# A change to a kernel

A Trainium2 kernel in Tile. Each change is traced through the code before it is run; then its result is given, and at the end why.

## The inputs

From the reference program:

~~~python
D_MODEL = 2048
BATCH = 1
SEQ = 256
DEPTH = 2
W_CONV = D_MODEL // 2
HEAD_DIM = 64
N_Q_HEADS = (D_MODEL // 2) // HEAD_DIM
N_KV_HEADS = N_Q_HEADS // 4
GQA_GROUP = N_Q_HEADS // N_KV_HEADS
W_ATT = N_Q_HEADS * HEAD_DIM
W_KV = N_KV_HEADS * HEAD_DIM
W_MIX = W_CONV + W_ATT
IN_SPLITS = [W_CONV, W_CONV, W_CONV, W_ATT, W_KV, W_KV, W_ATT]
W_IN = sum(IN_SPLITS)
CONV_WIDTH = 31
CONV_PAD = CONV_WIDTH // 2
WINDOW = 128
BLK = 128
NUM_BUCKETS = 32
MAX_DISTANCE = 128
PLE_DIM = 256
EPS = 1e-6
NEG = -1e30
DEPTH_2 = 1
D_MIX = D_MODEL
RWKV_HEAD = 64
RWKV_WIDTH = D_MIX // 2
RWKV_HEADS = RWKV_WIDTH // RWKV_HEAD
DECAY_LORA = 64
AAA_LORA = 64
GATE_LORA = 160
GN_EPS = 64e-5
QK_NOPE = 128
QK_ROPE = 64
V_HEAD = 128
MLA_WIDTH = D_MIX - RWKV_WIDTH
MLA_HEADS = MLA_WIDTH // V_HEAD
Q_LORA = 512
KV_LORA = 512
ROPE_THETA = 10000.0
Q_BLOCK = 128
D_FF = 5632
CONV_W = 3
NORM_EPS = 1e-6
NEG_INF = -1e30
D_IN = sum(IN_SPLITS_2)
_drawn_inputs = setup_inputs
def setup_inputs(seed=0):
    out = dict(first_inputs(seed))
    for name, value in second_inputs(seed + 1).items():
        if name != "x":
            out[name + "_2"] = value
    return out
def setup_inputs(seed=0):
    import zlib
    import numpy as np
    out = dict(_drawn_inputs(seed))
    spreads = {}
    factors = {'norm_g': 4.811,
     'conv_b': 3.686,
     'cln_g': 6.134,
     'cln_b': 7.198,
     'sink': 8.0,
     'pe_g': 3.612,
     'rwkv_w2_2': 32.399,
     'rwkv_k_k_2': 15.575,
     'rwkv_gn_w_2': 11.149,
     'rwkv_gn_b_2': 31.183,
     'mla_q_norm_g_2': 8.0,
     'mla_kv_norm_g_2': 5.586,
     'ffn_conv_b_2': 19.193,
     'rwkv_k_a_2': 3.38,
     'ffn_norm_g_2': 5.172}
    for name, (base, spread) in spreads.items():
        noise = np.random.default_rng([zlib.crc32(name.encode()), seed]).standard_normal(out[name].shape)
        drawn = base * np.exp(spread * noise) if base else spread * noise
        out[name] = jnp.asarray(drawn.astype(out[name].dtype))
    for name, factor in factors.items():
        out[name] = (out[name] * factor).astype(out[name].dtype)
    return out
~~~

## The kernel

This version passes the check below. Parts that the changes do not touch are left out, as marked.

~~~python
from contextlib import ExitStack
import numpy as np
import concourse.bass as bass
import concourse.tile as tile
from concourse import mybir
F32 = mybir.dt.float32
F32R = mybir.dt.float32r
I32 = mybir.dt.int32
AF = mybir.ActivationFunctionType
ALU = mybir.AluOpType
PSUM = bass.MemoryType.PSUM
DRAM = bass.MemoryType.DRAM
D = 2048
KD = D // 128
SEQ = 256
EPS = 1e-6
NEG = -1e30
NREL = 511
def _const_block():
    p = np.arange(128)
    f = np.arange(128)
    t = np.arange(64)
# ... lines 23 to 50 left out
_CB = _const_block()
# ... lines 52 to 55 left out
def _const_array():
    return np.ascontiguousarray(np.concatenate([v.astype(np.float32) for v in _CB.values()], axis=1))
# ... lines 58 to 72 left out
def bc(ap, n):
    p, x = ap.shape
    return ap.unsqueeze(1).to_broadcast([p, n, x])
class Kern:
    HP, RP = 1200, 6000
    def __init__(self, ctx, tc, A, out, dbg=None):
        self.ctx, self.tc, self.nc, self.A, self.out, self.dbg = ctx, tc, tc.nc, A, out, dbg
        pool = lambda name, bufs, **kw: ctx.enter_context(tc.tile_pool(name=name, bufs=bufs, **kw))
        self.cp = pool("cp", 1)
        self.xs = pool("xs", 8)
        self.wr = pool("wr", 4)
        self.wp = pool("wp", 3)
        self.pl = pool("pl", 3, space=PSUM)
        self.dr = pool("dr", 1, space=DRAM)
        self.uid = 0
        self.vcols = {}
    def nm(self, s):
        self.uid += 1
        return f"{s}_{self.uid}"
    def psum(self, kind, shape, name):
        if self.ph == "b" and kind == "tr":
            kind = "m"
        n = {"o": 1, "p": 1, "m": 1}.get(kind, 2)
        return self.ps.tile(shape, F32, tag=kind, bufs=n, name=self.nm(name))
    def behind(self, ins, other):
        self.tc.add_manual_dep(ins.ins, other.ins.name,
                               mybir.DependencyInfo(mybir.DependencyClass.NoSync, mybir.DependencyReason.DATA), reason="order")
    def dump(self, name, ap):
        if self.dbg and name in self.dbg:
            self.nc.sync.dma_start(self.dbg[name], ap)
    def dump_h(self, name):
        if self.dbg and name in self.dbg:
            for u in range(2):
                self.nc.sync.dma_start(self.dbg[name][:, 8 * u : 8 * u + 8, :], self.hT[u][:])
    def load_consts(self):
        nc, A = self.nc, self.A
        c = self.cp.tile([128, 256], F32, name="cblk")
        self.ident, self.ones = c[:, 0:128], c[:, 128:256]
        self.c = {"ident": self.ident, "ones": self.ones}
        with self.tc.high_priority(offset=20000):
            nc.sync.dma_start(self.ident, A["c_blk"][:, 0:128])
        nc.gpsimd.memset(self.ones, 1.0)
    def vec_cols(self, key, rows, pool=None, eng=None):
# ... lines 116 to 118 left out
        st = self.wk.tile([128, 128], F32, tag="vst", bufs=2, name=self.nm("vst"))
# ... lines 120 to 129 left out
        cols = (pool or self.cp).tile([128, n], F32, name=f"vc_{key}")
# ... lines 131 to 137 left out
    def rsqrt(self, in_ap, scale, eps, tag, pool=None, op1=ALU.add):
# ... lines 139 to 141 left out
        t = lambda s: self.w1.tile([p, n], F32, tag=f"rs{s}_{n}" + ("g" if tag == "rkg" else ""), name=self.nm("rs"))
        x, t1 = t("x"), t("t")
        y = pool.tile([p, n], F32, tag=tag, name=self.nm(tag))
# ... lines 145 to 153 left out
    def rs_cols(self, acc, scale, eps, tag, mul=None, pool=None):
# ... lines 155 to 161 left out
        if mul is not None:
            m = self.wk.tile([128, 2], F32, tag="rcm", name=self.nm("rcm"))
# ... lines 164 to 167 left out
    def bcast(self, rc, tag, pool=None):
        nc = self.nc
        if self.ph == "b":
            rx = self.wk.tile([128, 2, 128], F32, tag="ko", name=self.nm("rbx"))
        else:
            rx = self.w1.tile([128, 2, 128], F32, tag="rbx", name=self.nm("rbx"))
# ... lines 174 to 177 left out
        r = (pool or self.wk).tile([128, SEQ], F32, tag=tag, name=self.nm(tag))
        nc.scalar.copy(r[:], pt[:].rearrange("p b c -> p (b c)"))
        return r
    def slot(self, dt, name):
        return self.xs.tile([128, 8, SEQ], dt, tag="x8", name=self.nm(name))
    def new_split(self, n=2):
        return [self.slot(F32R, "xh") for _ in range(n)], [self.slot(F32R, "xl") for _ in range(n)]
    @staticmethod
    def at(T, k, n=None):
        t = T[k // 8]
        return t[:, k % 8, :] if n is None else t[:, k % 8 : k % 8 + n, :]
    def split_pair(self, S, kt, src):
        nc = self.nc
        h, l = self.at(S[0], kt, 2), self.at(S[1], kt, 2)
        nc.scalar.copy(h, src)
        nc.vector.tensor_tensor(l, src, h.bitcast(F32), ALU.subtract)
    def split_scaled(self, S, kt, src, g):
        nc = self.nc
        h, l = self.at(S[0], kt), self.at(S[1], kt)
        nc.scalar.activation(h, src, AF.Copy, scale=g)
        nc.vector.scalar_tensor_tensor(l, src, g, h.bitcast(F32), ALU.mult, ALU.subtract)
    def wsplit(self, src, shape):
        nc = self.nc
        hi = self.wp.tile(shape, F32R, tag="whi", name=self.nm("whi"))
        lo = self.wp.tile(shape, F32R, tag="wlo", name=self.nm("wlo"))
        nc.scalar.copy(hi[:], src)
        self.lo = nc.vector.tensor_tensor(lo[:], src, hi[:].bitcast(F32), ALU.subtract)
        return hi, lo
    def lin(self, w, row0, kts, c0, S, nt=2, tokens=False, pieces=None):
        nc = self.nc
        xh, xl = S
        ps = self.pl.tile([128, 2, SEQ], F32, tag="lin", name=self.nm("lin"))
        raws = []
        for b in range(0, len(kts), 4):
# ... lines 212 to 215 left out
            r = self.wr.tile([128, 4, 256], F32, tag="wraw", name=self.nm("wraw"))
            o = 0
            for p0, n in pieces or [(c0, nt * 128)]:
                src = w[row0 + ks[0] * 128 : row0 + (ks[-1] + 1) * 128, p0 : p0 + n]
                nc.sync.dma_start(r[:, : len(ks), o : o + n], src.rearrange("(k p) c -> p k c", p=128))
                o += n
            raws.append((r, ks))
            hp.__exit__(None, None, None)
        first, last = (0, kts[0]), (nt - 1, kts[-1])
# ... lines 225 to 240 left out
    def stat_new(self):
        if self.ph == "b":
            return {"n": 0, "acc": self.sqt()}
        return {"n": 0, "acc": self.wk.tile([128, 2, SEQ], F32, tag="acc", bufs=self.accb, name=self.nm("acc"))}
    def sqt(self):
        if self.ph == "b":
            return self.wk.tile([128, 2, SEQ], F32, tag="ko", name=self.nm("sq"))
        return self.w1.tile([128, 2, SEQ], F32, tag="sq", name=self.nm("sq"))
    def stat_add(self, st, src, scale_cols=None):
        nc = self.nc
        first = st["n"] == 0
        st["n"] += 1
        dst = st["acc"] if first else self.sqt()
        if scale_cols is None:
            nc.scalar.activation(dst[:], src, AF.Square)
        else:
            for t in range(2):
                nc.scalar.activation(dst[:, t, :], src[:, t, :], AF.Square, scale=scale_cols[t])
        if not first:
            nc.vector.tensor_tensor(st["acc"][:], st["acc"][:], dst[:], ALU.add)
    def load_x(self):
        nc, A = self.nc, self.A
        self.hT = [self.w1.tile([128, 8, SEQ], F32, name=f"hT{u}") for u in range(2)]
        x = A["x"][0]
        S = self.new_split()
# ... lines 266 to 268 left out
        sums = self.wk.tile([128, 2, 4], F32, tag="xsum", bufs=1, name="xsum")
# ... lines 270 to 274 left out
        for half, xr in enumerate(xrs):
            for pr in range(2):
                kt = half * 4 + pr * 2
                ps = self.psum(("tr", "sc")[pr], [128, 2, SEQ], "xt")
                for t in range(2):
                    for b in range(2):
# ... lines 281 to 287 left out
        for half, xr in enumerate(xrs):
            for b in range(2):
                sq = self.w1.tile([128, 2, SEQ], F32, tag="sq", name=self.nm("sq"))
                ins = nc.scalar.activation(sq[:].rearrange("p a c -> p (a c)"), xr[:, b, :], AF.Square, accum_out=sums[:, b, half : half + 1])
                self.behind(ins, last)
        rc = self.wk.tile([128, 2], F32, tag="rcm", name="rc0")
# ... lines 294 to 296 left out
    def bias_table(self):
        nc, A = self.nc, self.A
        rb = self.w1.tile([33, 16], F32, tag="rb", name="rb")
        oh = self.w1.tile([33, NREL], F32, tag="sq", name="oh")
# ... lines 301 to 303 left out
        ps = self.psum("o", [16, NREL], "bps")
        nc.tensor.matmul(ps[:], lhsT=rb[:], rhs=oh[:], start=True, stop=True)
        F = self.w1.tile([16, NREL], F32, tag="sg", name="bF")
        nc.vector.tensor_copy(F[:], ps[:])
        self.btab = self.dr.tile([16, 128, NREL], F32, name="btab")
        nc.gpsimd.dma_start(self.btab[:], F[:].unsqueeze(1).to_broadcast([16, 128, NREL]))
    def bias_src(self, h):
        flat = self.btab[h].rearrange("a b -> (a b)")
        n = 128 * (NREL - 1)
        return flat[127 : 127 + n].rearrange("(q c) -> q c", c=NREL - 1)[:, :384]
    def silu_pair(self, ps, r2, tag, bufs=2):
        nc = self.nc
        z = self.wk.tile([128, 2, SEQ], F32, tag=tag, bufs=bufs, name=self.nm("z"))
        nc.vector.tensor_tensor(z[:], ps[:], r2, ALU.mult)
        nc.scalar.activation(z[:], z[:], AF.Silu)
        return z
    def gated(self, pv, pg, r2, other):
        nc = self.nc
        sg = self.w1.tile([128, 2, SEQ], F32, tag="sg", name=self.nm("sg"))
        ap = self.wk.tile([128, 2, SEQ + 30], F32, tag="apad", bufs=4, name=self.nm("apad"))
# ... lines 324 to 333 left out
    def layer1(self, i, S, st):
# ... lines 335 to 343 left out
        cy = self.w1.tile([128, 8, SEQ], F32, tag="cy", name=self.nm("cy"))
        apads = []
        ps = []
        for j in range(8):
            ps.append(self.lin(w_in, 0, kall, (j % 2) * 1024 + j // 2 * 256, S))
            first = self.lo0
            if j % 2 == 0 and j > 0:
                apads.append(self.gated(*ps[j - 2 : j], r2, first))
                if (i, j) == (0, 2):
                    self.vectors(0)
        apads.append(self.gated(*ps[6:8], r2, None))
        V = self.v1[i]
        pk = self.lin(w_in, 0, kall, 4096, S)
        kT = self.w1.tile([128, 2, SEQ], F32, tag="sg", name=self.nm("kT"))
# ... lines 358 to 360 left out
        for h in range(2):
# ... lines 362 to 364 left out
            nc.scalar.copy(half(kl, 1 - h)[:, h], half(kl, h)[:, h].bitcast(F32))
        pv = self.lin(w_in, 0, kall, 4352, S, tokens=True)
        vd = self.w1.tile([128, 2, 4, 64], F32, tag="vd", name=self.nm("vd"))
        for b in range(2):
            nc.scalar.activation(vd[:, b].rearrange("p j c -> p (j c)"), pv[:, b, :], AF.Copy, scale=rc[:, b : b + 1])
        Y = self.new_split()
        tail = None
        for j in range(4):
            pq = self.lin(w_in, 0, kall, 3072 + j * 256, S)
            q = self.wk.tile([128, 2, SEQ], F32, tag="q", name=self.nm("q"))
            nc.vector.scalar_tensor_tensor(q[:], pq[:], 0.125, r2, ALU.mult, ALU.mult)
            qs = self.wk.tile([128, 4, SEQ], F32R, tag="qs", name=self.nm("qs"))
            qv = qs[:].rearrange("p (a b) c -> p b a c", b=2)
            for h in range(2):
                nc.scalar.copy(half(qv, h)[:, h], half(q, h))
                nc.vector.tensor_tensor(half(q, h), half(q, h), half(qv, h)[:, h].bitcast(F32), ALU.subtract)
                nc.scalar.copy(half(qv, 1 - h)[:, h], half(q, h))
            pb = self.lin(w_in, 0, kall, 4608 + j * 256, S, tokens=True)
            gz = self.wk.tile([128, 2, SEQ], F32, tag="gz", name=self.nm("gz"))
            for b in range(2):
                nc.scalar.activation(gz[:, b, :], pb[:, b, :], AF.Silu, scale=rc[:, b : b + 1])
            self.attend1(i, j, qs, vd, gz, Y)
            if j == 2:
                E = self.embed_new(i)
# ... lines 389 to 401 left out
        acc = self.wk.tile([128, 2, SEQ], F32, tag="acc", bufs=self.accb, name=self.nm("lnacc"))
        for c in range(0, 8, 2):
# ... lines 404 to 407 left out
            else:
                sq = self.w1.tile([128, 2, SEQ], F32, tag="sq", name=self.nm("sq"))
# ... lines 410 to 412 left out
        for j in range(4):
            pz = self.lin(w_in, 0, kall, 2048 + j * 256, S)
            zz = self.silu_pair(pz, r2, "s", 4)
            y = cy[:, 2 * j : 2 * j + 2, :]
            nc.vector.tensor_tensor(y, y, bc(rl[:], 2), ALU.mult)
# ... lines 418 to 433 left out
        X = self.new_split()
# ... lines 435 to 441 left out
        N = self.new_split()
        st2 = self.stat_new()
        gn = self.ng[i + 1]
        for j in range(8):
            ps = self.lin(A["w_pg"][i], 0, kall, j * 256, X)
            sg = self.w1.tile([128, 2, SEQ], F32, tag="sg", name=self.nm("sg"))
            nc.scalar.activation(sg[:], ps[:], AF.Sigmoid)
            e = self.wk.tile([128, 2, SEQ], F32, tag="q", name=self.nm("e"))
# ... lines 450 to 462 left out
    def attend1(self, i, j, q, vd, gz, Y):
        nc = self.nc
        sk = self.sink[i][:, 4 * j : 4 * j + 4]
        mx = self.wk.tile([128, 4, 2], F32, tag="mx", name=self.nm("mx"))
        den = self.wk.tile([128, 4, 2], F32, tag="den", name=self.nm("den"))
        ex = self.wk.tile([128, 4, 2], F32, tag="ex", name=self.nm("ex"))
        s4 = []
        for g in range(4):
            h = 4 * j + g
            bt = self.wk.tile([128, 384], F32, tag="bt", name=self.nm("bt"))
            nc.gpsimd.dma_start(bt[:], self.bias_src(h))
            ps = self.psum("sc", [128, 2, SEQ], "sc")
            for qb in range(2):
                for u in range(2):
                    nc.tensor.matmul(ps[:, qb, :], lhsT=q[:, g, qb * 128 : qb * 128 + 128], rhs=self.ks[u][:, j, :],
                                     start=(u == 0), stop=(u == 1))
            s = self.wk.tile([128, 2, SEQ], F32, tag="s", bufs=4, name=self.nm("s"))
            for qb in range(2):
                o = 128 * (1 - qb)
                nc.vector.tensor_tensor_reduce(s[:, qb, :], ps[:, qb, :], bt[:, o : o + SEQ], 1.0, sk[:, g : g + 1],
                                               ALU.add, ALU.max, mx[:, g, qb : qb + 1])
            s4.append(s)
        nc.vector.tensor_tensor(ex[:], sk.unsqueeze(2).to_broadcast([128, 4, 2]), mx[:], ALU.subtract)
        nc.vector.tensor_scalar(mx[:], mx[:], -1.0, None, ALU.mult)
# ... lines 487 to 494 left out
        for g in range(4):
# ... lines 496 to 500 left out
            pT = self.wk.tile([128, 2, SEQ], F32, tag="pT", name=self.nm("pT"))
# ... lines 502 to 506 left out
        on = self.wk.tile([128, 2, 4, 64], F32, tag="pT", name=self.nm("on"))
# ... lines 508 to 516 left out
    def embed_new(self, i):
        nc, A = self.nc, self.A
        pr = self.w1.tile([128, 2, 256], F32, tag="pr", name=self.nm("pr"))
        nc.gpsimd.dma_start(pr[:], A["p"][i, 0].rearrange("(b p) c -> p b c", p=128))
        ps = self.psum("tr", [128, 2, SEQ], "ppt")
        for t in range(2):
            for b in range(2):
                nc.tensor.transpose(ps[:, t, b * 128 : b * 128 + 128], pr[:, b, t * 128 : t * 128 + 128], self.ident)
        P = self.w1.tile([128, 4, SEQ], F32R, tag="pp", name=self.nm("pp"))
        nc.scalar.copy(P[:, 0:2, :], ps[:])
        nc.vector.tensor_tensor(P[:, 2:4, :], ps[:], P[:, 0:2, :].bitcast(F32), ALU.subtract)
        return {"P": P, "st": self.stat_new(), "tab": self.dr.tile([128, KD, SEQ], F32, name=f"etab{i}")}
    def embed_part(self, i, q, E):
# ... lines 530 to 532 left out
        for j in (2 * q, 2 * q + 1):
            pe = self.pl.tile([128, 2, SEQ], F32, tag="lin", name=self.nm("lin"))
# ... lines 535 to 537 left out
            ev = self.wk.tile([128, 2, SEQ], F32, tag="q", name=self.nm("ev"))
# ... lines 539 to 542 left out
    def embed_scale(self, E):
        return self.bcast(self.rs_cols(E["st"]["acc"], 1.0 / D, EPS, "rc")[:], "re", pool=self.w1)
    def shift_pair(self, ps, m, out):
        nc = self.nc
        n = ps.shape[1]
        pp = self.wk.tile([128, 2, SEQ + 1], F32, tag="pp", bufs=1, name=self.nm("pp"))
        nc.gpsimd.memset(pp[:, :, 0:1], 0.0)
        cur = pp[:, :n, 1 : SEQ + 1]
        nc.vector.tensor_tensor(cur, ps, bc(self.rr[:], n), ALU.mult)
        for t in range(n):
            nc.scalar.activation(out[t], pp[:, t, 1 : SEQ + 1], AF.Copy, scale=self.omu[:, m + t : m + t + 1])
            nc.vector.scalar_tensor_tensor(out[t], pp[:, t, 0:SEQ], self.mu[:, m + t : m + t + 1], out[t], ALU.mult, ALU.add)
    def t2(self, name, tag="t2"):
        return self.wk.tile([128, 2, SEQ], F32, tag=tag, bufs={"t2": 4, "kk": 2, "OT": 2}[tag], name=self.nm(name))
    def mixers(self, upto):
        nc, A = self.nc, self.A
        w = A["w_in_2"][0]
        kall = list(range(KD))
        X = self.X2
        v2 = lambda ap: ap.rearrange("(k p) -> k p", p=128)
        o1 = CB["dup"][0]
        cb = self.w1.tile([128, o1 - 256], F32, name="cblk2")
        nc.gpsimd.dma_start(cb[:], A["c_blk"][:, 256:o1])
        for k, (o, n) in CB.items():
            if 256 <= o < o1:
                self.c[k] = cb[:, o - 256 : o - 256 + n]
        self.kdr = [self.dr.tile([128, 3, 2, SEQ], F32, name=f"kdr{G}") for G in range(4)]
        self.ydr = self.dr.tile([128, 8, SEQ], F32, name="ydr")
        va = self.vb
        omka = self.cp.tile([128, 8], F32, name="omka")
        nc.vector.tensor_scalar(omka[:], va["ka"], -1.0, 1.0, ALU.mult, ALU.add)
        self.omka = omka
        self.mu = self.vcols["c"][:, 0:27]
        self.omu = self.w1.tile([128, 27], F32, name="omu")
        nc.vector.tensor_scalar(self.omu[:], self.mu, -1.0, 1.0, ALU.mult, ALU.add)
        ps = self.lin(w, 0, kall, 3072, X)
        hw = self.sqt()
        self.hwz = self.w1.tile([128, SEQ], F32, name="hwz")
        self.hg = self.w1.tile([128, 2, SEQ], F32, name="hg")
        self.shift_pair(ps[:], 24, [hw[:, 0, :], hw[:, 1, :]])
        nc.scalar.activation(self.hwz[0:64, :], hw[0:64, 0, :], AF.Tanh)
        nc.scalar.copy(self.hwz[64:128, :], hw[64:128, 0, :])
        nc.scalar.activation(self.hg[:, 0, :], hw[:, 1, :], AF.Sigmoid)
        ps = self.lin(w, 0, kall, None, X, nt=1, pieces=[(3296, 64), (4384, 64)])
        kpe = self.wk.tile([128, SEQ], F32, tag="r", bufs=1, name="kpe")
        self.shift_pair(ps[:, 0:1, :], 26, [kpe[:]])
        nc.gpsimd.memset(self.hg[0:32, 1, :], 0.0)
        nc.scalar.activation(self.hg[32:64, 1, :], kpe[32:64, :], AF.Sigmoid)
        self.bigs = self.make_bigs()
        self.lob, self.lo_ = (self.w1.tile([128, 16, 64], F32, name=n) for n in ("lob", "lo"))
        self.xoc = self.w1.tile([128, 8, 32], F32, name="xoc")
        MT, CQ = 1, 3
        for G in range(4):
            if G == CQ:
                self.mla_inputs(w, X)
            if G == MT:
                self.mla_tables(kpe)
            self.rkv_lin(G, w, X)
            with self.tc.high_priority(offset=self.RP):
                P = self.rwkv_prepare(G)
            if G > 0:
                with self.tc.high_priority(offset=self.RP):
                    self.rwkv_chunks(G - 1, last)
            last = P
        with self.tc.high_priority(offset=self.RP):
            self.rwkv_chunks(3, last)
        if CQ == 4:
            self.mla_inputs(w, X)
        cq, ck = self.cqk
        self.mla_s = self.slot(F32, "mla"), self.slot(F32, "mla")
        Ym = [self.slot(F32R, "yh")], [self.slot(F32R, "yl")]
        for hp in range(4):
            self.mla_pair(hp, cq, ck, Ym)
        wo = A["w_out_2"][0]
        Yr = [self.slot(F32R, "yh")], [self.slot(F32R, "yl")]
        h2 = [self.slot(F32, "h2") for _ in range(2)]
        rf = self.bcast(self.rfc[:], "rq", pool=self.w1)
        for u in range(2):
            nc.gpsimd.dma_start(h2[u][:], self.hdr[:, 8 * u : 8 * u + 8, :])
            for k in range(8):
                nc.vector.scalar_tensor_tensor(h2[u][:, k, :], h2[u][:, k, :], self.fg[:, 8 * u + k : 8 * u + k + 1], rf[:],
                                               ALU.mult, ALU.mult)
        def load_y(G):
            yt = self.sqt()
            nc.gpsimd.dma_start(yt[:], self.ydr[:, 2 * G : 2 * G + 2, :])
            self.split_pair(Yr, 2 * G, yt[:])
        for j in range(8):
            ps = self.lin(wo, 1024, list(range(8)), j * 256, Ym)
            hh = self.at(h2, 2 * j, 2)
            nc.vector.tensor_tensor(hh, hh, ps[:], ALU.add)
        for G in range(3):
# ... lines 634 to 643 left out
        self.x2 = self.dr.tile([128, KD, SEQ], F32, name="x2")
# ... lines 645 to 677 left out
    def head_scale(self, sq, scale, eps, op1, kind, tag):
        nc = self.nc
        ss = self.psum(kind, [128, 2, 2, 2], "ss")
        for b in range(2):
            for t in range(2):
                nc.tensor.matmul(ss[:, b, t, :], lhsT=sq[:, t, b * 128 : b * 128 + 128], rhs=self.c["hsel"],
                                 start=True, stop=True)
        rk = self.rsqrt(ss[:].rearrange("p b t h -> p (b t h)"), scale, eps, "rk" + tag, op1=op1)
        rv = rk[:].rearrange("p (b t h) -> p b t h", b=2, t=2)
# ... lines 687 to 694 left out
    def rkv_lin(self, G, w, X):
        nc, V = self.nc, self.vb
        for u, c0 in enumerate((1024, 0, 2048)):
            ps = self.lin(w, 0, list(range(KD)), c0 + G * 256, X)
            m0 = c0 // 128 + 2 * G
            o = self.wk.tile([128, 2, SEQ], F32, tag="ko", name=self.nm("ko"))
            self.shift_pair(ps[:], m0, [o[:, 0, :], o[:, 1, :]])
            nc.gpsimd.dma_start(self.kdr[G][:, u], o[:])
    def rwkv_prepare(self, G):
        nc, A, V = self.nc, self.A, self.vb
        C = float(np.exp(-0.5))
        col = lambda key, t: V[key][:, 2 * G + t : 2 * G + t + 1]
        pck = lambda ap: ap.rearrange("p a (c t) -> p (a c) t", t=64)
        krv = [self.wk.tile([128, 2, SEQ], F32, tag=t, bufs=1 if t == "r_" else 2, name=self.nm(t)) for t in ("k_", "r_", "v_")]
# ... lines 709 to 711 left out
        la = self.wk.tile([128, 256], F32, tag="la", bufs=1, name=self.nm("la"))
        nc.gpsimd.dma_start(la[0:64, :], A["rwkv_w2_2"][0][:, G * 256 : G * 256 + 256])
        nc.gpsimd.dma_start(la[64:128, :], A["rwkv_a2_2"][0][:, G * 256 : G * 256 + 256])
        pw = self.psum("p", [128, 2, SEQ], "pw")
        for t in range(2):
            nc.tensor.matmul(pw[:, t, :], lhsT=la[0:64, t * 128 : t * 128 + 128], rhs=self.hwz[0:64, :], start=True, stop=True)
        sg, cum = (self.wk.tile([128, 2, SEQ], F32, tag="cum", name=self.nm("cum")) for _ in range(2))
        for t in range(2):
            nc.scalar.activation(sg[:, t, :], pw[:, t, :], AF.Sigmoid, bias=col("w0", t))
        pa_ = self.psum("p", [128, 2, SEQ], "pa")
        for t in range(2):
            nc.tensor.matmul(pa_[:, t, :], lhsT=la[64:128, t * 128 : t * 128 + 128], rhs=self.hwz[64:128, :], start=True, stop=True)
        sa = self.t2("sa")
        for t in range(2):
            nc.scalar.activation(sa[:, t, :], pa_[:, t, :], AF.Sigmoid, bias=col("a0", t))
        for t in range(2):
            nc.vector.tensor_tensor_scan(cum[:, t, :], self.again[:], sg[:, t, :], 0.0, ALU.mult, ALU.add)
        e1 = self.wk.tile([128, 8, 65], F32, tag="e1", bufs=1, name=self.nm("e1"))
        nc.gpsimd.memset(e1[:, :, 0:1], 1.0)
        nc.scalar.activation(e1[:, :, 1:65], pck(cum[:]), AF.Exp, scale=-C)
        pend = self.wk.tile([128, 8, 1], F32, tag="pend", name=self.nm("pend"))
        nc.scalar.copy(pend[:], e1[:, :, 64:65])
        e2 = self.t2("e2")
        nc.scalar.activation(e2[:], cum[:], AF.Exp, scale=C)
        kk = self.t2("kk", "kk")
        sq = self.t2("sq")
        for t in range(2):
            nc.scalar.activation(kk[:, t, :], kt[:, t, :], AF.Copy, scale=col("kk", t))
        nc.scalar.activation(sq[:], kk[:], AF.Square)
        pb = self.head_scale(sq, 1.0, 1e-24, ALU.max, "p", "t2")
        nc.vector.tensor_tensor(kk[:], kk[:], pb[:], ALU.mult)
        AR = self.wk.tile([128, 8, 2, 64], F32, tag="AR", name=self.nm("AR"))
        Aq, Rq = AR[:, :, 0, :], AR[:, :, 1, :]
        nc.vector.scalar_tensor_tensor(Aq, pck(kk[:]), -1.0, e1[:, :, 0:64], ALU.mult, ALU.mult)
        nc.vector.tensor_tensor(kk[:], kk[:], sa[:], ALU.mult)
        nc.vector.tensor_tensor(kk[:], kk[:], e2[:], ALU.mult)
        bd = self.bigs[6]
        for h in range(2):
            hs = slice(64 * h, 64 * h + 64)
            nc.scalar.copy(bd[hs, :, hs], pck(kk[:])[hs])
        nc.vector.tensor_tensor(Rq, pck(rt), e1[:, :, 1:65], ALU.mult)
        AB = pck(self.t2("AB")[:])
        XOc = self.xoc[32 * (G % 2) :]
        par = 64 * (G % 2)
        LB = self.heads(self.lob, par)
        for u in range(2):
            us = slice(4 * u, 4 * u + 4)
            pg = self.psum("p", [128, 4, 2, 64], "pg")
            for c in range(4):
                nc.tensor.matmul(pg[:, c], lhsT=bd[:, 4 * u + c, :], rhs=AR[:, 4 * u + c], start=True, stop=True)
            nc.vector.tensor_tensor(AB[:, us], pg[:, :, 0, :], bc(self.c["m_d32"], 4), ALU.mult)
            for h in range(2):
                o = 64 * h
                nc.scalar.copy(XOc[o : o + 32, us], pg[o : o + 32, :, 0, 32:64])
                self.masked(LB[:, h, u], pg[o : o + 64, :, 1, :], "m_incl", h)
        Tc, Tt = self.tri_inverse(G, AB)
        for t in range(2):
            nc.scalar.activation(sq[:, t, :], sa[:, t, :], AF.Identity, scale=col("ka", t),
                                 bias=self.omka[:, 2 * G + t : 2 * G + t + 1])
        nc.vector.tensor_tensor(kt, kt, sq[:], ALU.mult)
        for t in range(2):
            nc.vector.scalar_tensor_tensor(sq[:, t, :], rt[:, t, :], col("rk", t), kt[:, t, :], ALU.mult, ALU.mult)
        pbn = self.psum("p", [128, 2, SEQ], "pbn")
        for t in range(2):
            nc.tensor.matmul(pbn[:, t, :], lhsT=self.c["blk64"], rhs=sq[:, t, :], start=True, stop=True)
        bv = self.wk.tile([128, 2, SEQ], F32, tag="bv", name=self.nm("bv"))
        nc.vector.tensor_tensor(bv[:], vt, pbn[:], ALU.mult)
        nc.vector.tensor_tensor(kt, kt, e2[:], ALU.mult)
        return dict(V=vt, B=kk[:], K=kt, AR=AR, LO=self.lob[par : par + 64], bv=bv, XOc=XOc, Tc=Tc, Tt=Tt, pend=pend)
    @staticmethod
    def heads(X, p0):
        return X[p0 : p0 + 64].rearrange("p (c u h) t -> p h u c t", c=4, u=2)
    def masked(self, out, ps, mask, h):
        m = self.c[mask][64 * h : 64 * h + 64].unsqueeze(1).to_broadcast([64, 4, 64])
        self.nc.vector.tensor_tensor(out, ps, m, ALU.mult)
    def tri_inverse(self, G, AB):
        nc = self.nc
        xd = self.dr.tile([32, 32, 32], F32, tag=f"xd{G}", name=self.nm("xd"))
        td = self.dr.tile([32, 8, 4, 32], F32, tag=f"td{G}", name=self.nm("td"))
        small = lambda s, tag="tri": self.wk.tile([128, 8, 32], F32, tag=tag, name=self.nm(s))
        Lc = small("Lc")
        nc.vector.tensor_tensor(Lc[:], AB[:, :, 0:32], AB[:, :, 32:64], ALU.add)
        nc.scalar.dma_start(xd[:].rearrange("(c q) j i -> (q j) c i", q=4), Lc[:])
        L = self.wk.tile([128, 768], F32, tag="L", bufs=1, name=self.nm("L"))
        L0, L1 = L[:, 0:512].rearrange("p (j i) -> p j i", i=32), L[:, 512:768].rearrange("p (j i) -> p j i", i=16)
        for q in range(4):
            qs = slice(32 * q, 32 * q + 32)
            nc.scalar.dma_start(L0[qs], xd[:, 0:16, :])
            nc.scalar.dma_start(L1[qs], xd[:, 16:32, 16:32])
        T, tmp = small("T"), small("Tt")
        o, n = CB["tinit"]
        nc.gpsimd.dma_start(T[:], self.A["c_blk"][:, o : o + n].rearrange("p (c i) -> p c i", c=8))
# ... lines 804 to 806 left out
            tj = T[:, 0:n, j : j + 1].to_broadcast([128, n, m])
            nc.vector.tensor_tensor(tmp[:, 0:n, 0:m], lj, tj, ALU.mult)
            nc.vector.tensor_tensor(T[:, 0:n, j + 1 : 32], T[:, 0:n, j + 1 : 32], tmp[:, 0:n, 0:m], ALU.add)
        for q in range(4):
            nc.scalar.dma_start(td[:, :, q, :], T[32 * q : 32 * q + 32, :, :])
        Tc, Tt = small("Tc", "trc"), small("Ttr", "trc")
        nc.scalar.dma_start(Tc[:], td[:].rearrange("(c h) e q i -> (h e q) c i", h=4))
        nc.vector.transpose(Tt[:], Tc[:])
        return Tc, Tt
    def rwkv_chunks(self, G, P):
        nc, A, V = self.nc, self.A, self.vb
        col = lambda key, t: V[key][:, 2 * G + t : 2 * G + t + 1]
        pck = lambda ap: ap.rearrange("p a (c t) -> p (a c) t", t=64)
        uc = lambda ap: ap.rearrange("p (u c) t -> p u c t", u=2)
        L1, L3, RV, RT, XO, bd, _ = self.bigs
        LO = self.lo_
        AR, Tc, Tt, pend, XOc = (P[k] for k in ("AR", "Tc", "Tt", "pend", "XOc"))
        pd = self.wk.tile([64, 16, 1], F32, tag="pd", name=self.nm("pd"))
        for h in range(2):
            hs = slice(64 * h, 64 * h + 64)
            nc.scalar.copy(pd[:].rearrange("p (c u h) t -> p h u c t", c=4, u=2)[:, h], uc(pend[hs]))
            nc.scalar.copy(bd[hs, :, hs], pck(P["K"])[hs])
            nc.scalar.copy(self.heads(L1, 0)[:, h], uc(AR[hs, :, 0, :]))
            nc.scalar.copy(self.heads(RT, 0)[:, h], uc(AR[hs, :, 1, :]))
        nc.scalar.copy(LO[0:64], P["LO"])
        for key, dst, p0 in (("V", RV, 64), ("B", L3, 0), ("K", L3, 64)):
            for u in range(2):
                pt = self.psum("sc", [64, 4, 128], "ptn")
                for c in range(4):
                    nc.tensor.transpose(pt[:, c, :], pck(P[key])[:, 4 * u + c, :], self.ident)
                nc.scalar.copy(self.heads(dst, p0)[:, :, u].rearrange("p h c t -> p c h t"),
                               pt[:].rearrange("p c (h t) -> p c h t", h=2))
        for u in range(2):
            pg = self.psum("sc", [128, 4, 2, 64], "pg")
            for c in range(4):
                nc.tensor.matmul(pg[:, c], lhsT=bd[:, 4 * u + c, :], rhs=AR[:, 4 * u + c], start=True, stop=True)
            for h in range(2):
                o = 64 * h
                self.masked(self.heads(LO, 64)[:, h, u], pg[o : o + 64, :, 1, :], "m_incl", h)
                self.masked(self.heads(L1, 64)[:, h, u], pg[o : o + 64, :, 0, :], "m_strict", h)
        for h in range(0, 128, 64):
            nc.scalar.copy(XO[h : h + 32, :, h + 32 : h + 64], XOc[h : h + 32])
        pz = self.psum("sc", [128, 8, 32], "pz")
        for c in range(8):
            nc.tensor.matmul(pz[:, c, :], lhsT=XO[:, c, :], rhs=Tt[:, c, :], start=True, stop=True)
        T0 = self.heads(RT, 64)
        for h in range(2):
            for q in range(0, 64, 32):
                nc.scalar.copy(T0[q : q + 32, h, :, :, q : q + 32], uc(Tc[64 * h + q : 64 * h + q + 32]))
        for h in range(0, 128, 64):
            nc.scalar.copy(XO[h + 32 : h + 64, :, h : h + 32], pz[h + 32 : h + 64])
        pz = self.psum("sc", [128, 8, 32], "pz")
        for c in range(8):
            nc.tensor.matmul(pz[:, c, :], lhsT=XO[:, c, :], rhs=Tc[:, c, :], start=True, stop=True)
        for h in range(2):
            nc.scalar.copy(T0[0:32, h, :, :, 32:64], uc(pz[64 * h : 64 * h + 32]))
        Y = self.t2("Y", "OT")[:].rearrange("p b (a v) -> p b a v", v=64)
        small = lambda tag, p=64, **kw: self.wk.tile([p, 4, 64], F32, tag=tag, name=self.nm(tag), **kw)
        for c in range(4):
            es = range(4 * c, 4 * c + 4)
            now, nxt = slice(4 * c, 4 * c + 4), slice(4 * c + 4, 4 * c + 8)
            rows = slice(64, 128) if c == 0 else slice(0, 128)
            pr = self.psum("sc", [64, 4, 64], "pch")
            for a, e in enumerate(es):
                nc.tensor.matmul(pr[:, a, :], lhsT=L1[rows, e, :], rhs=RV[rows, e, :], start=True, stop=True)
            po = self.psum("o", [64, 4, 64], "po")
            if c > 0:
                for a, e in enumerate(es):
                    nc.tensor.matmul(po[:, a, :], lhsT=RT[0:64, e, :], rhs=RV[0:64, e, :], start=(a == 0), stop=False)
            R = small("ch", 128)
            nc.scalar.copy(R[64:128], pr[:])
            pu = self.psum("sc", [64, 4, 64], "pch")
            for a, e in enumerate(es):
                nc.tensor.matmul(pu[:, a, :], lhsT=RT[64:128, e, :], rhs=R[64:128, a, :], start=True, stop=True)
            nc.scalar.copy(RV[0:64, now, :], pu[:])
            if c < 3:
                pn = self.psum("sc", [64, 4, 64], "pch")
                for a, e in enumerate(es):
                    nc.tensor.matmul(pn[:, a, :], lhsT=L3[:, e, :], rhs=RV[:, e, :], start=True, stop=True)
            for a, e in enumerate(es):
                nc.tensor.matmul(po[:, a, :], lhsT=LO[:, e, :], rhs=RV[:, e, :], start=(c == 0 and a == 0), stop=(a == 3))
            if c < 3:
                pe = lambda sl: pd[:, sl].to_broadcast([64, 4, 64])
                if c == 0:
                    nc.vector.tensor_tensor(RV[0:64, nxt, :], pn[:], pe(now), ALU.mult)
                else:
                    nc.vector.tensor_tensor(RV[0:64, nxt, :], pn[:], pe(now), ALU.mult)
                    nc.vector.tensor_tensor(RV[0:64, nxt, :], RV[0:64, nxt, :], SP[:], ALU.add)
                if c < 2:
                    SP = small("SP", bufs=1)
                    nc.vector.tensor_tensor(SP[:], RV[0:64, nxt, :], pe(nxt), ALU.mult)
            nc.scalar.copy(Y[64 * (c % 2) : 64 * (c % 2) + 64, c // 2], po[:])
        f2 = lambda ap: ap.rearrange("p b a v -> p (b a) v")
        per = lambda ap: ap.unsqueeze(2).to_broadcast([128, 8, 64])
        mean = self.wk.tile([128, 8], F32, tag="gm", name=self.nm("gm"))
        nc.vector.tensor_reduce(mean[:], f2(Y), axis=mybir.AxisListType.X, op=ALU.add)
        nc.vector.tensor_scalar(mean[:], mean[:], -1.0 / 64, None, ALU.mult)
        nc.vector.tensor_tensor(f2(Y), f2(Y), per(mean[:]), ALU.add)
        sq = self.t2("sq", "OT")
        nc.scalar.activation(sq[:], Y.rearrange("p b a v -> p b (a v)"), AF.Square)
        var = self.wk.tile([128, 8], F32, tag="gm", name=self.nm("gm"))
        nc.vector.tensor_reduce(var[:], sq[:].rearrange("p b (a v) -> p (b a) v", v=64), axis=mybir.AxisListType.X, op=ALU.add)
        rs = self.rsqrt(var[:], 1.0 / 64, 64e-5, "rkg")
        nc.vector.tensor_tensor(f2(Y), f2(Y), per(rs[:]), ALU.mult)
        pt = self.psum("o", [128, 2, SEQ], "pgn")
        for t in range(2):
            for b in range(2):
                nc.tensor.transpose(pt[:, t, b * 128 : b * 128 + 128], Y[:, b, 2 * t : 2 * t + 2, :].rearrange("p a v -> p (a v)"),
                                    self.ident)
        OT = sq
        for t in range(2):
            nc.scalar.activation(OT[:, t, :], pt[:, t, :], AF.Identity, scale=col("gw", t), bias=col("gb", t))
        nc.vector.tensor_tensor(OT[:], OT[:], P["bv"][:], ALU.add)
        ga = self.wk.tile([128, 2, 256], F32, tag="ga", bufs=1, name=self.nm("ga"))
        nc.gpsimd.dma_start(ga[:, 0, :], A["rwkv_g2_2"][0][0:128, G * 256 : G * 256 + 256])
        nc.gpsimd.dma_start(ga[0:64, 1, :], A["rwkv_g2_2"][0][96:160, G * 256 : G * 256 + 256])
        pg = self.psum("o", [128, 2, SEQ], "pgt")
        for t in range(2):
            for u, n in ((0, 128), (1, 64)):
                nc.tensor.matmul(pg[:, t, :], lhsT=ga[0:n, u, t * 128 : t * 128 + 128], rhs=self.hg[0:n, u, :],
                                 start=(u == 0), stop=(u == 1))
        nc.vector.tensor_tensor(OT[:], OT[:], pg[:], ALU.mult)
        nc.gpsimd.dma_start(self.ydr[:, 2 * G : 2 * G + 2, :], OT[:])
    def make_bigs(self):
        out = []
        for _ in range(2):
            sl = self.slot(F32, "big")
            v = sl[:].rearrange("p a c -> p (a c)").rearrange("p (u e t) -> p u e t", u=2, t=64)
            out += [v[:, 0], v[:, 1]]
        self.nc.gpsimd.memset(out[3][96:128, :, 0:32], 0.0)
        for u in range(3):
            out.append(self.w1.tile([128, 8, 128], F32, name=f"big{u}")[:])
            self.nc.gpsimd.memset(out[4 + u], 0.0)
        self.again = self.w1.tile([128, SEQ], F32, name="again")
        self.nc.gpsimd.memset(self.again[:], 1.0)
        self.nc.gpsimd.memset(self.again[:].rearrange("p (c t) -> p c t", t=64)[:, :, 0:1], 0.0)
        return out
    def rope_tables(self):
        nc, A = self.nc, self.A
        sl = self.w1.tile([128, 4, SEQ], F32, name="rope")
        t1, t2 = (self.wk.tile([128, 2, SEQ], F32, tag="ko", name=self.nm("ko")) for _ in range(2))
        pi = t1[:, 0, :].bitcast(I32)
        nc.gpsimd.dma_start(pi, A["positions_2"].to_broadcast([128, SEQ]))
        ang, k = t1[:, 1, :], t2[:, 0, :]
        nc.vector.tensor_copy(ang, pi)
        nc.vector.tensor_scalar(ang, ang, self.c["invf"], None, ALU.mult)
        out = []
        for u, q, add in ((0, 0.25, float(np.pi / 2)), (1, 0.0, 0.0)):
            x = sl[:, u, :]
            nc.vector.tensor_scalar(k, ang, float(1 / (2 * np.pi)), q, ALU.mult, ALU.add)
            nc.vector.tensor_scalar(k, k, 12582912.0, None, ALU.add)
            nc.vector.tensor_scalar(k, k, -12582912.0, None, ALU.add)
            src = ang
            for cst in (6.28125, 0.0019350051879882812, 3.0199159819567e-07):
                nc.vector.scalar_tensor_tensor(x, k, -cst, src, ALU.mult, ALU.add)
                src = x
            if add:
                nc.vector.tensor_scalar(x, x, add, None, ALU.add)
            nc.vector.tensor_scalar(x, x, 3.1415925, -3.1415925, ALU.min, ALU.max)
            nc.scalar.activation(x, x, AF.Sin)
            out.append(x)
        return out + [sl[:, 2:4, :]]
    def rawk(self, w, c0, n, k0, nk):
        r = self.wr.tile([128, nk, n], F32, tag="wraw", name=self.nm("wraw"))
        self.nc.sync.dma_start(r[:], w[k0 * 128 : (k0 + nk) * 128, c0 : c0 + n].rearrange("(k p) c -> p k c", p=128))
        return r
    def mm3(self, ps, parts):
        nc = self.nc
        n = len(parts)
        for i, (lh, ll, rh, rl) in enumerate(parts):
            nc.tensor.matmul(ps, lhsT=lh, rhs=rh, start=(i == 0), stop=False)
            nc.tensor.matmul(ps, lhsT=lh, rhs=rl, start=False, stop=False)
            nc.tensor.matmul(ps, lhsT=ll, rhs=rh, start=False, stop=(i == n - 1))
    def mla_tables(self, kpe):
# ... lines 981 to 984 left out
        t1, tk = (self.wk.tile([128, 2, SEQ], F32, tag="ko", name=self.nm("ko")) for _ in range(2))
        dup = t1[:, 0, 0:128]
        nc.gpsimd.dma_start(dup, self.A["c_blk"][:, CB["dup"][0] : CB["dup"][0] + 128])
        pk = self.psum("m", [128, 2, SEQ], "pkr")
        nc.tensor.matmul(pk[:, 0, :], lhsT=dup, rhs=kpe[:], start=True, stop=True)
        kd = t1[:, 1, :]
        nc.scalar.copy(kd, pk[:, 0, :])
        nc.tensor.matmul(pk[:, 1, :], lhsT=self.c["rot"], rhs=kd, start=True, stop=True)
        nc.vector.tensor_tensor(tk[:, 0, :], pk[:, 0, :], cos, ALU.mult)
        nc.vector.tensor_tensor(tk[:, 1, :], pk[:, 1, :], sin, ALU.mult)
# ... lines 995 to 999 left out
    def mla_pair(self, hp, cq, ck, Y):
# ... lines 1001 to 1008 left out
        def part(c0, n):
            out = []
            for r in raws:
                hi, lo = self.wsplit(r[:, :, :, c0 : c0 + n], [128, 2, 2, n])
                out += [(hi[:, k], lo[:, k]) for k in range(2)]
            return out
        ps = self.pl.tile([128, 2, SEQ], F32, tag="lin", name=self.nm("lin"))
        W = part(0, 128)
# ... lines 1017 to 1019 left out
        W = part(128, 64)
        ps = self.pl.tile([128, 2, SEQ], F32, tag="lin", name=self.nm("lin"))
        both = lambda ap: ap.rearrange("p h c -> p (h c)")
        self.mm3(ps[:, 0, :], [(both(W[k][0]), both(W[k][1]), cq[0][:, k, :], cq[1][:, k, :]) for k in range(4)])
        nc.vector.tensor_tensor(qp[:, 0, :], ps[:, 0, :], self.rq[:], ALU.mult)
        pr = self.psum("m", [128, SEQ], "pr")
        nc.tensor.matmul(pr[:], lhsT=self.c["rot"], rhs=qp[:, 0, :], start=True, stop=True)
        nc.vector.tensor_tensor(qp[:, 1, :], pr[:], sin, ALU.mult)
        nc.vector.tensor_tensor(qp[:, 0, :], qp[:, 0, :], cos, ALU.mult)
        nc.vector.tensor_tensor(qp[:, 0, :], qp[:, 0, :], qp[:, 1, :], ALU.add)
        W = []
# ... lines 1031 to 1034 left out
        ps = self.pl.tile([128, 2, SEQ], F32, tag="lin", name=self.nm("lin"))
# ... lines 1036 to 1039 left out
        ps = self.pl.tile([128, 2, SEQ], F32, tag="lin", name=self.nm("lin"))
# ... lines 1041 to 1047 left out
        for h in range(2):
# ... lines 1049 to 1051 left out
            st = self.wk.tile([128, 4], F32, tag="mst", name=self.nm("mst"))
            for qb in range(2):
                n = 128 * (qb + 1)
                qs = slice(qb * 128, qb * 128 + 128)
                nc.tensor.matmul(ps[:, qb, 0:n], lhsT=qn[:, h, qs], rhs=kn[:, h, 0:n], start=True, stop=False)
                nc.tensor.matmul(ps[:, qb, 0:n], lhsT=qp[:, 0, qs], rhs=kz[:, h, 0:n], start=False, stop=True)
                nc.vector.tensor_tensor_reduce(s[:, qb, 0:n], ps[:, qb, 0:n], self.c["causal"][:, 256 - n : 256], 1.0, -3e38,
                                               ALU.add, ALU.max, st[:, qb : qb + 1])
# ... lines 1060 to 1075 left out
            hs = slice(h * 128, h * 128 + 128)
            nc.tensor.matmul(po[:, 0:128], lhsT=vn[:, 0, hs], rhs=pT[:, 0, 0:128], start=True, stop=True)
            nc.tensor.matmul(po[:, 128:256], lhsT=vn[:, 0, hs], rhs=pT[:, 0, 128:256], start=True, stop=False)
            nc.tensor.matmul(po[:, 128:256], lhsT=vn[:, 1, hs], rhs=pT[:, 1, 128:256], start=False, stop=True)
            nc.scalar.copy(yp[:, h, :], po[:])
        self.split_pair(Y, 2 * hp, yp)
    def ffn(self):
# ... lines 1083 to 1086 left out
        for t0, t1 in ((0, 32), (32, 44)):
            rows = [(f"w{k}", A["ffn_conv_w_2"][0][k, t0 * 128 : t1 * 128].rearrange("(k p) -> k p", p=128)) for k in range(3)]
            rows.append(("b", A["ffn_conv_b_2"][0][t0 * 128 : t1 * 128].rearrange("(k p) -> k p", p=128)))
            cvec.append(self.vec_cols(f"ff{t0}", rows))
        cv = lambda key, t: cvec[t // 32][key][:, t % 32 : t % 32 + 1]
        r2 = bc(self.rx[:], 2)
        self.hT = [self.w1.tile([128, 8, SEQ], F32, name=f"hF{u}") for u in range(2)]
        for u in range(2):
            nc.gpsimd.dma_start(self.hT[u][:], self.x2[:, 8 * u : 8 * u + 8, :])
        fin = {"n": 0, "acc": self.w1.tile([128, 2, SEQ], F32, tag="facc", name="facc")}
# ... lines 1097 to 1099 left out
        for part, nt in enumerate((16, 14, 14)):
            Z = self.new_split()
            for j in range(0, nt, 2):
                c = t0 + j
                pg = self.lin(wg, 0, kall, c * 128, self.XF)
                gp = self.wk.tile([128, 2, SEQ + 2], F32, tag="gp", name=self.nm("gp"))
                nc.gpsimd.memset(gp[:, :, 0:2], 0.0)
                nc.vector.tensor_tensor(gp[:, :, 2 : SEQ + 2], pg[:], r2, ALU.mult)
                y = self.wk.tile([128, 2, SEQ], F32, tag="fy", name=self.nm("fy"))
# ... lines 1109 to 1113 left out
                sg = self.wk.tile([128, 2, SEQ], F32, tag="fs", name=self.nm("fs"))
# ... lines 1115 to 1147 left out
    def phase(self, name):
        st = ExitStack()
        self.ph = name
        self.accb = 1 if name == "b" else 2
        self.wk = st.enter_context(self.tc.tile_pool(name="wk" + name, bufs=2))
        self.w1 = st.enter_context(self.tc.tile_pool(name="w1" + name, bufs=1))
        self.ps = st.enter_context(self.tc.tile_pool(name="ps" + name, bufs=2, space=PSUM))
        return st
    def run(self, upto=99):
        self.load_consts()
        with self.phase("a"):
            if self.block1(upto):
                return
        with self.phase("b"):
            self.mixers(upto)
        if upto == 2:
            return
        with self.phase("c"):
            self.ffn()
    def vectors(self, i):
        nc, A = self.nc, self.A
        v2 = lambda ap: ap.rearrange("(k p) -> k p", p=128)
        def conv_cols(c4):
            res = self.vec_cols(f"cw{i}{c4}", [(str(c), A["conv_w"][i][:, c * 128 : c * 128 + 128])
                                               for c in range(4 * c4, 4 * c4 + 4)], pool=self.w1)
            return [res[str(c)] for c in range(4 * c4, 4 * c4 + 4)]
        cw = conv_cols(0)
        if i == 0:
# ... lines 1176 to 1181 left out
            fa = self.cp.tile([128, KD], F32, name="fa")
            nc.vector.tensor_tensor(fa[:], a["fg"], a["ag"], ALU.mult)
            self.ng = [None, a["g1"], fa[:]]
            for l in range(2):
                V = {"pe_g": a[f"pe{l}"], "conv_b": a[f"cb{l}"], "cln_g": (a["lg0"], b["lg1"])[l], "cln_b": b[f"lb{l}"]}
                self.v1.append(V)
                sk = self.cp.tile([128, 16], F32, name=f"sink{l}")
                nc.gpsimd.dma_start(sk[:], A["sink"][l : l + 1, :].to_broadcast([128, 16]))
                self.sink.append(sk)
            self.bias_table()
        else:
# ... lines 1193 to 1203 left out
    def block1(self, upto):
        nc = self.nc
        self.v1, self.sink = [], []
        self.ks = [self.w1.tile([128, 4, SEQ], F32R, name=f"k{u}") for u in "hl"]
        S, st = self.load_x()
        self.hdr = self.dr.tile([128, KD, SEQ], F32, name="hdr")
        for i in range(2):
# ... lines 1211 to 1213 left out
            if upto <= i:
                return True
        rfc = self.rs_cols(st["acc"], 1.0 / D, EPS, "rfc", pool=self.cp)
        rac = self.rs_cols(self.stf["acc"], 1.0 / D, EPS, "rac", mul=rfc[:])
        self.rrc = self.cp.tile([128, 2], F32, name="rrc")
# ... lines 1219 to 1222 left out
CONSTS = {"c_blk": _const_array, "c_onehot": _bucket_onehot}
_INS = ["x", "p", "norm_g", "w_in", "conv_w", "conv_b", "cln_g", "cln_b", "sink", "rel_bias", "w_out", "w_pe", "pe_g",
# ... lines 1225 to 1228 left out
def kernel(**inputs):
# ... lines 1230 to 1237 left out
    for key, a in arrays.items():
        A[key[3:-5]] = nc.dram_tensor(key, a.shape, mybir.dt.from_np(a.dtype), kind="ExternalInput").ap()
    out = nc.dram_tensor("out_0_dram", (1, SEQ, D), F32, kind="ExternalOutput").ap()
    with tile.TileContext(nc, schedule_with_timeline_sim=True) as tc, ExitStack() as ctx:
        Kern(ctx, tc, A, out).run()
    r = run_bass_kernel_spmd(nc, [arrays], core_ids=[0])
    return r.results[0]["out_0_dram"]
~~~

## The check

Each version is built for the chip and then run in the instruction-level simulator with its race detector on. The run must end, and the outputs must be finite and agree with the reference within bounds. A version can fail by a data race, a semaphore race, a deadlock, NaN or inf, wrong values, a read of memory that it has not written, or a refusal by the build. The simulator fills memory that was never written with NaN and refuses most reads of bytes that still belong to an earlier tile. Tile gives a tile its slot at its first write; tiles of one tag take their slots in the order in which the code first writes them, while other ready work may be reordered; a deadlock over slots is found when the kernel is built. The race detector takes semaphore waits and drains, with what follows from them, as order. Queue order serves between TensorE's matmuls and transposes, except in the row-tile case below; on another engine it does not order a compute instruction's write after an earlier compute instruction's read, whatever the distance. It also counts as data races, when nothing orders them, two engines on one PSUM bank and 32-partition quadrant, reads included; two matmuls from different row tiles of one tiling mode into one bank and quadrant; and two Pool instructions in which different Q7 cores both read or both write the same 16 partitions, the cores being counted from each operand's start partition. A wait on an engine's compute instruction covers its earlier compute instructions. Most reads of SBUF or PSUM bytes last written under another tensor's name are refused, padding included.

## Change 1, to the kernel above

~~~diff
--- before.py
+++ after.py
@@ -590,7 +590,6 @@
         nc.scalar.activation(self.hg[32:64, 1, :], kpe[32:64, :], AF.Sigmoid)
         self.bigs = self.make_bigs()
         self.lob, self.lo_ = (self.w1.tile([128, 16, 64], F32, name=n) for n in ("lob", "lo"))
-        self.xoc = self.w1.tile([128, 8, 32], F32, name="xoc")
         MT, CQ = 1, 3
         for G in range(4):
             if G == CQ:
@@ -751,7 +750,7 @@
             nc.scalar.copy(bd[hs, :, hs], pck(kk[:])[hs])
         nc.vector.tensor_tensor(Rq, pck(rt), e1[:, :, 1:65], ALU.mult)
         AB = pck(self.t2("AB")[:])
-        XOc = self.xoc[32 * (G % 2) :]
+        XOc = self.wk.tile([128, 8, 32], F32, tag="XOc", name=self.nm("XOc"))
         par = 64 * (G % 2)
         LB = self.heads(self.lob, par)
         for u in range(2):
@@ -844,22 +843,23 @@
                 o = 64 * h
                 self.masked(self.heads(LO, 64)[:, h, u], pg[o : o + 64, :, 1, :], "m_incl", h)
                 self.masked(self.heads(L1, 64)[:, h, u], pg[o : o + 64, :, 0, :], "m_strict", h)
-        for h in range(0, 128, 64):
-            nc.scalar.copy(XO[h : h + 32, :, h + 32 : h + 64], XOc[h : h + 32])
-        pz = self.psum("sc", [128, 8, 32], "pz")
-        for c in range(8):
-            nc.tensor.matmul(pz[:, c, :], lhsT=XO[:, c, :], rhs=Tt[:, c, :], start=True, stop=True)
+        pz = self.psum("sc", [32, 2, 8, 32], "pz")
+        for h in range(2):
+            for c in range(8):
+                nc.tensor.matmul(pz[:, h, c, :], lhsT=XOc[64 * h : 64 * h + 32, c, :], rhs=Tt[64 * h : 64 * h + 32, c, :],
+                                 start=True, stop=True)
         T0 = self.heads(RT, 64)
         for h in range(2):
             for q in range(0, 64, 32):
                 nc.scalar.copy(T0[q : q + 32, h, :, :, q : q + 32], uc(Tc[64 * h + q : 64 * h + q + 32]))
-        for h in range(0, 128, 64):
-            nc.scalar.copy(XO[h + 32 : h + 64, :, h : h + 32], pz[h + 32 : h + 64])
-        pz = self.psum("sc", [128, 8, 32], "pz")
-        for c in range(8):
-            nc.tensor.matmul(pz[:, c, :], lhsT=XO[:, c, :], rhs=Tc[:, c, :], start=True, stop=True)
+        nc.scalar.copy(XO[96:128], pz[:])
+        pz = self.psum("sc", [32, 2, 8, 32], "pz")
         for h in range(2):
-            nc.scalar.copy(T0[0:32, h, :, :, 32:64], uc(pz[64 * h : 64 * h + 32]))
+            for c in range(8):
+                e = 4 * (c % 4) + 2 * (c // 4) + h
+                nc.tensor.matmul(pz[:, h, c, :], lhsT=XO[96:128, h, c, :], rhs=RT[96:128, e, 32:64], start=True, stop=True)
+        for h in range(2):
+            nc.scalar.copy(T0[0:32, h, :, :, 32:64], uc(pz[:, h]))
         Y = self.t2("Y", "OT")[:].rearrange("p b (a v) -> p b a v", v=64)
         small = lambda tag, p=64, **kw: self.wk.tile([p, 4, 64], F32, tag=tag, name=self.nm(tag), **kw)
         for c in range(4):
@@ -934,9 +934,10 @@
             v = sl[:].rearrange("p a c -> p (a c)").rearrange("p (u e t) -> p u e t", u=2, t=64)
             out += [v[:, 0], v[:, 1]]
         self.nc.gpsimd.memset(out[3][96:128, :, 0:32], 0.0)
-        for u in range(3):
+        out.append(self.w1.tile([128, 2, 8, 32], F32, name="xo")[:])
+        for u in range(2):
             out.append(self.w1.tile([128, 8, 128], F32, name=f"big{u}")[:])
-            self.nc.gpsimd.memset(out[4 + u], 0.0)
+            self.nc.gpsimd.memset(out[5 + u], 0.0)
         self.again = self.w1.tile([128, SEQ], F32, name="again")
         self.nc.gpsimd.memset(self.again[:], 1.0)
         self.nc.gpsimd.memset(self.again[:].rearrange("p (c t) -> p c t", t=64)[:, :, 0:1], 0.0)
~~~

### Trace

**Step 1. The hunks in order.**
- Hunk 1 removes the persistent tile `self.xoc` [128, 8, 32] from pool `w1`.
- Hunk 2 makes `XOc` a fresh tile per `rwkv_prepare` call: pool `wk` (bufs 2), tag "XOc", [128, 8, 32].
- Hunk 3a drops the copy of `XOc` into the block matrix `XO`. The first `pz` becomes [32, 2, 8, 32], tag "sc", written by 16 matmuls with operands at partitions 64h..64h+31.
- Hunk 3b copies `pz` into `XO[96:128]`. The second `pz` has the same shape and tag, and its 16 matmuls read `XO[96:128, h, c, :]` and `RT[96:128, e, 32:64]`. The final copy reads `pz[:, h]`.
- Hunk 4 makes `XO` the tile "xo" [128, 2, 8, 32] with no memset, and keeps two zeroed [128, 8, 128] tiles at indices 5 and 6.

**Step 2. `make_bigs` indices.** The two slots give `out[0..3]` = L1, L3, RV, RT. "xo" is `out[4]`. For u = 0, 1 the append creates index 5, 6 and `memset(out[5 + u], 0.0)` zeroes that same tile. The unpacking `L1, L3, RV, RT, XO, bd, _` and `bd = self.bigs[6]` still get seven entries with both `bd` tiles zeroed.

**Step 3. Space.** `w1` loses `xoc` (8·32·4 = 1024 B) and one big tile (4096 B) and gains "xo" (2048 B). `wk` gains 2 × 1024 B. The net is −1024 B per partition. `pz` grows from 1024 B to 2·8·32·4 = 2048 B, exactly one bank; tag "sc" already holds `pg` [128, 4, 2, 64] of 2048 B, so the bank count is unchanged.

**Step 4. Slots of tag "XOc".** Code order is prepare(0), prepare(1), chunks(0), prepare(2), chunks(1), prepare(3), chunks(2), chunks(3). Tiles 0 and 1 take the two slots. Tile 2 needs the release of tile 0, whose last readers are the matmuls in chunks(0). Do those depend on prepare(2)? They read `XOc` and `Tt` of G = 0 and a "sc" slot, none produced by prepare(2). Tile 3 waits on chunks(1) likewise. The waits point backward in program order, so no cycle forms.

**Step 5. Who writes the bytes read.** `nc.scalar.copy(XOc[o : o + 32, us], pg[o : o + 32, :, 0, 32:64])` with o = 0, 64 and u = 0, 1 fills partitions 0..31 and 64..95, all 8 chunks. The new matmuls read `XOc[0:32]` and `XOc[64:96]`, which are exactly those. `nc.vector.transpose(Tt[:], Tc[:])` writes all of `Tt`. `XO[96:128]` is written whole by `nc.scalar.copy(XO[96:128], pz[:])` before its first read, and nothing touches partitions 0..95 of "xo", so the missing memset costs nothing.

**Step 6. Values of the first product.** Before, `XO[h : h+32, c, h+32 : h+64]` held `XOc`, so output rows h+32..h+63 were `XOc[h:h+32, c].T @ Tt[h:h+32, c]`. After, `pz[:, h, c, :]` is `XOc[64h:64h+32, c].T @ Tt[64h:64h+32, c]`, the same product, placed at partitions 0..31. Each matmul has `start=True, stop=True` on its own 32 columns (column offset 256h + 32c). The Trainium skill's page "PSUM — Partial Sum Buffer" states that the first-matmul flag clears status bits and not data, so earlier blocks in the bank survive.

**Step 7. Values of the second product.** Before, the useful rows were Z.T @ `Tc[64h+32 : 64h+64, c]`. After, the rhs is `RT[96:128, e, 32:64]`. `T0 = self.heads(RT, 64)` splits the index as `(c u h)` with c = 4, u = 2, h = 2, so the index is 4·c' + 2·u + h, and `uc` splits chunk c as u = c // 4, c' = c % 4. The q = 32 copy writes `T0[32:64, h, :, :, 32:64]`, which is RT partitions 96..127, columns 32..63, from `Tc[64h+32 : 64h+64]`. Trips: h = 0, c = 0 gives e = 0; h = 0, c = 5 gives 4 + 2 + 0 = 6, matching c' = 1, u = 1; h = 1, c = 7 gives 12 + 2 + 1 = 15. The index agrees, and those bytes are written before the read. `uc(pz[:, h])` is [32, 2, 4, 32], the shape of `T0[0:32, h, :, :, 32:64]`.

**Step 8. Row tiles of the first `pz`.** The Trainium skill's page "TensorE: Matmul & The Clock Gate" states that the row of the tile position follows the start partition of `lhsT` and `rhs`, at 0, 32, 64 or 96, and the column follows the output's start partition. All 16 matmuls have K = 32 and M = 32, one tiling mode.
- h = 0, c = 0..7: operands at partition 0, tile (0, 0), output bytes 0..1023, partitions 0..31.
- h = 1, c = 0..7: operands at partition 64, tile (64, 0), output bytes 1024..2047, partitions 0..31.

Both halves lie in one 2048 B tile, so in one bank, and in quadrant 0. Does anything order (h = 0, c = 7) before (h = 1, c = 0)? They are adjacent on TensorE with no instruction between them. The outputs are disjoint columns, so no data dependency joins them. The waits of the h = 1 matmuls are on the ScalarE copies into `XOc` and the VectorE transpose into `Tt`, and neither follows from the h = 0 matmuls. Between two TensorE instructions Tile gives queue order only, which does not serve across row tiles. The Trainium skill's page "PSUM — Partial Sum Buffer" states that different row tiles may not access one bank at once, that software must synchronise them, and that such writes raise the collision error. The check names this pair as a data race. The removed code had K = 128 for all eight matmuls, one row tile, so the conflict is new. It occurs first in chunks(0).

**Step 9. The second `pz` and its neighbours.** All 16 matmuls have both operands at partition 96, tile (96, 0), a single row tile, so queue order covers them. They read `XO`, written by the ScalarE copy that waits for the first `pz`, which orders them after the first group. Slot reuse under "sc" waits on the release by the PSUM readers. Both readers of each `pz` are on ScalarE, so no second engine reads the bank.

**Step 10. Legality.** Operands are fp32 in SBUF, `lhsT` and `rhs` share a start partition, and outputs start at PSUM partition 0 with 32 columns. Position 96 is among the listed tile positions; a builder refusal of it is not shown by any printed line. The copy from PSUM partitions 0..31 to SBUF 96..127 covers 32 partitions from quadrant starts on both sides.

**Step 11. Weighing.** Values, coverage, slots and space close. The row tiles 0 and 64 writing one bank and quadrant without a wait is certain on every schedule, from G = 0. A build refusal, of partition 96 or of this bank sharing, would come earlier but has no support in the printed lines. The forecast is a data race on the first `pz` in `rwkv_chunks`.

Verdict before the run: it fails with a data race (chance of passing: 4 in 100).

### Result

The version failed with a data race.

~~~text
PsumBankConflict: PSUM bank conflict (core 0): PE WRITE(pz_1734_13679) and the earlier PE WRITE(pz_1734_13679) both use PSUM bank 5, partitions 0-31, and nothing orders them: the earlier instruction is PE instruction #9046 and engine PE is only synchronized with PE instructions through #9028. PSUM collision: two Tensor Engine matmuls from different row tiles (stationary operands at SBUF partitions 0 and 64, tiling mode 32x32) write the same PSUM bank quadrant (partitions 0-31 and 0-31) without ordering. The PE array runs different row tiles of one tiling mode concurrently; on trn2 this is NRT error 1004 (PSUM_COLLISION) at 4 or more fp32 columns per matmul and silently wrong sums at 1-2 columns.
Prior Instruction I-13687 :  PE Matmult out=[dt.float32@pz_1734_13679_set+224:[[512, 32], [1, 32]]] in=[dt.float32@Ttr_1637_12983_set+224:[[256, 32], [1, 32]], dt.float32@XOc_1627_12878_set+224:[[256, 32], [1, 32]]] start_tensor_calc=True stop_tensor_calc=True tile_size=(32, 32) tile_position=(0, 0) 
Current Instruction I-13688 :  PE Matmult out=[dt.float32@pz_1734_13679_set+256:[[512, 32], [1, 32]]] in=[dt.float32@Ttr_1637_12983_set+16384:[[256, 32], [1, 32]], dt.float32@XOc_1627_12878_set+16384:[[256, 32], [1, 32]]] start_tensor_calc=True stop_tensor_calc=True tile_size=(32, 32) tile_position=(64, 0) 
~~~

## Trying a fix

Step 8 found this: in `pz_1734_13679`, bank 5, partitions 0-31, I-13687 is h = 0, c = 7 (offset 224, position (0, 0)) and I-13688 is h = 1, c = 0 (offset 256, position (64, 0)). Each half needs its own PSUM tile; the second product stays at partition 96.

~~~diff
--- before.py
+++ after.py
@@ -844,14 +844,14 @@
                 self.masked(self.heads(LO, 64)[:, h, u], pg[o : o + 64, :, 1, :], "m_incl", h)
                 self.masked(self.heads(L1, 64)[:, h, u], pg[o : o + 64, :, 0, :], "m_strict", h)
-        pz = self.psum("sc", [32, 2, 8, 32], "pz")
         for h in range(2):
+            pz = self.psum("sc", [32, 8, 32], "pz")
             for c in range(8):
-                nc.tensor.matmul(pz[:, h, c, :], lhsT=XOc[64 * h : 64 * h + 32, c, :], rhs=Tt[64 * h : 64 * h + 32, c, :],
+                nc.tensor.matmul(pz[:, c, :], lhsT=XOc[64 * h : 64 * h + 32, c, :], rhs=Tt[64 * h : 64 * h + 32, c, :],
                                  start=True, stop=True)
+            nc.scalar.copy(XO[96:128, h], pz[:])
         T0 = self.heads(RT, 64)
         for h in range(2):
             for q in range(0, 64, 32):
                 nc.scalar.copy(T0[q : q + 32, h, :, :, q : q + 32], uc(Tc[64 * h + q : 64 * h + q + 32]))
-        nc.scalar.copy(XO[96:128], pz[:])
         pz = self.psum("sc", [32, 2, 8, 32], "pz")
         for h in range(2):
~~~

The two row tiles now write separate tiles of tag "sc", which has two slots of one bank each, so they share no bank while both are live. A later tile takes a bank only after the ScalarE copy that waited for its matmuls. The bank count is unchanged and each copy frees its own slot, so no slot cycle appears. A fault that the first stop hid, in the product at partition 96, remains possible but finds no support in the code. Chance of passing: 90 in 100.

The patched version passed the check.

The run confirms that with one PSUM tile per half no row-tile conflict is reported and the outputs agree; the patched version was not run on a chip. The patch cures the fault: the two row tiles write separate banks and may still overlap, with no added wait between them. The try's words that each half needs its own PSUM tile are too strict, since a wait between the two groups of matmuls would also order the writes. The patch gives up the single copy into `XO[96:128]` and holds both "sc" slots for the first product, so the second `pz` takes a slot only once a copy has freed one.

## Why change 1 failed

The rule that decides the case comes from the message and from the PSUM page cited in step 8: two row tiles of one tiling mode must not write one bank and quadrant unordered, disjoint columns or not. That page reports the collision error on trn2, so a chip would be harmed. Before the change, each matmul of this product used K = 128, so all eight ran in one row tile and queue order served.

The trace in hindsight. Step 8 decided it and held. Step 9 miscounts when it speaks of both readers of each `pz`: in the failing version the first `pz` has one reader, `nc.scalar.copy(XO[96:128], pz[:])`, which is on ScalarE as the step says. Step 10 left open a refusal of tile position 96; the build went through, and the patched version keeps `XO[96:128, h, c, :]` and `RT[96:128, e, 32:64]`. It also keeps the "XOc" tag, the unzeroed "xo" and the index `e`, which bears out steps 4, 5 and 7 in the simulator.

To carry over. When a K = 128 block-diagonal matmul is split into K = 32 matmuls whose operands start at different partitions, list the row tile, bank and quadrant of each output. Two row tiles of one tiling mode must not write one bank and quadrant unordered; a wait between them or separate PSUM tiles cure it, since queue order on TensorE does not serve there.
